# A change to a kernel

A Trainium2 kernel in raw Bass. Each change is traced through the code before it is run; then its result is given, and at the end why.

## The inputs

From the reference program:

~~~python
D_MODEL = 1024
BATCH = 1
SEQ = 512
DEPTH = 2
DEC_BATCH = 8
DEC_SEQ = 8
PAST_LEN = 2048
PAGE_SIZE = 128
N_HEADS = 16
HEAD_DIM = D_MODEL // N_HEADS
KV_HEADS = 2
GROUP = N_HEADS // KV_HEADS
IDX_HEADS = 8
IDX_DIM = 64
TOPK_MAX = 256
WINDOW = 128
N_BUCKETS = 32
MAX_DISTANCE = 128
D_FF = 2688
RMS_EPS = 1e-6
Q_BLOCK = 128
N_A_LAYERS = (DEPTH + 1) // 2
N_B_LAYERS = DEPTH // 2
QW = N_HEADS * HEAD_DIM
KVW = KV_HEADS * HEAD_DIM
A_SPLITS = (QW, QW + KVW, QW + 2 * KVW, QW + 2 * KVW + IDX_HEADS * IDX_DIM,
            QW + 2 * KVW + IDX_HEADS * IDX_DIM + IDX_DIM)
A_IN = A_SPLITS[-1] + IDX_HEADS
B_SPLITS = (QW, QW + KVW)
B_IN = QW + 2 * KVW
NEG = float(np.finfo(np.float32).min)
kernel_name = 'hybrid_dsa_swa_macaron_step'
_drawn_inputs = setup_inputs
def setup_inputs(seed: int = 0) -> dict:
    key = jax.random.key(seed)
    ks = jax.random.split(key, 18)
    n_pages = PAST_LEN // PAGE_SIZE
    n_pool = (5 * DEC_BATCH * n_pages) // 4
    def nrm(k, shape, scale=1.0):
        return jax.random.normal(k, shape, jnp.float32) * scale
    page_table = jax.random.permutation(ks[5], n_pool)[:DEC_BATCH * n_pages].reshape(DEC_BATCH, n_pages).astype(jnp.int32)
    return {
        'x_prompt': nrm(ks[0], (BATCH, SEQ, D_MODEL)),
        'x_sample': nrm(ks[1], (DEC_BATCH, DEC_SEQ, D_MODEL)),
        'cache_kv': nrm(ks[2], (N_A_LAYERS, n_pool, PAGE_SIZE, 2, KV_HEADS, HEAD_DIM)),
        'cache_idx': nrm(ks[3], (N_A_LAYERS, n_pool, PAGE_SIZE, IDX_DIM)),
        'state_win_kv': nrm(ks[4], (N_B_LAYERS, DEC_BATCH, WINDOW, 2, KV_HEADS, HEAD_DIM)),
        'page_table': page_table,
        'rel_bias': nrm(ks[6], (N_BUCKETS, N_HEADS), 0.5),
        'ffn_norm': 1.0 + nrm(ks[7], (DEPTH, 2, D_MODEL), 0.1),
        'ffn_w_gate': nrm(ks[8], (DEPTH, 2, D_MODEL, D_FF), D_MODEL ** -0.5),
        'ffn_w_up': nrm(ks[9], (DEPTH, 2, D_MODEL, D_FF), D_MODEL ** -0.5),
        'ffn_w_down': nrm(ks[10], (DEPTH, 2, D_FF, D_MODEL), D_FF ** -0.5),
        'mix_norm': 1.0 + nrm(ks[11], (DEPTH, D_MODEL), 0.1),
        'a_w_in': nrm(ks[12], (N_A_LAYERS, D_MODEL, A_IN), D_MODEL ** -0.5),
        'a_w_out': nrm(ks[13], (N_A_LAYERS, QW, D_MODEL), QW ** -0.5),
        'b_w_in': nrm(ks[14], (N_B_LAYERS, D_MODEL, B_IN), D_MODEL ** -0.5),
        'b_w_out': nrm(ks[15], (N_B_LAYERS, QW, D_MODEL), QW ** -0.5),
        'b_sinks': nrm(ks[16], (N_B_LAYERS, N_HEADS)),
        'final_norm': 1.0 + nrm(ks[17], (D_MODEL,), 0.1),
    }
def setup_inputs(seed=0):
    import zlib
    import numpy as np
    out = dict(_drawn_inputs(seed))
    spreads = {}
    factors = {'b_sinks': 5.248}
    for name, (base, spread) in spreads.items():
        noise = np.random.default_rng([zlib.crc32(name.encode()), seed]).standard_normal(out[name].shape)
        drawn = base * np.exp(spread * noise) if base else spread * noise
        out[name] = jnp.asarray(drawn.astype(out[name].dtype))
    for name, factor in factors.items():
        out[name] = (out[name] * factor).astype(out[name].dtype)
    return out
~~~

## The kernel

This version passes the check below. Parts that the changes do not touch are left out, as marked.

~~~python
import itertools
import math
from contextlib import ExitStack
import concourse.bass as bass
import numpy as np
from concourse import mybir
F32 = mybir.dt.float32
F32R = mybir.dt.float32r
BF16 = mybir.dt.bfloat16
I32 = mybir.dt.int32
ALU = mybir.AluOpType
ACT = mybir.ActivationFunctionType
# ... lines 13 to 27 left out
HEADS, HD, KVH = 16, 64, 2
GRP = HEADS // KVH
# ... lines 30 to 51 left out
A_CHUNKS, B_CHUNKS = 1 + IH // 2 + 2 + GRP, 2 + GRP
# ... lines 53 to 77 left out
def mixer_memory(sb, L):
# ... lines 79 to 81 left out
    with ExitStack() as c:
        mb(c, "kT", [P, TOK])
        mb(c, "kvtok", [P, NTT, 2 * KVW])
        if L == "A":
# ... lines 86 to 89 left out
        mb(c, "nm", [P, NQT, KVH, GRP])
        mb(c, "rs", [P, NQT, KVH, GRP])
        mb(c, "ri", [P, NQT, KVH, GRP])
        mb(c, "es", [P, KVH, GRP])
        mb(c, "nsink", [P, KVH, GRP])
# ... lines 95 to 105 left out
        if L == "A":
# ... lines 107 to 124 left out
            with ExitStack() as c2:
                mb(c2, "kv0gap", [P, NPG * 2 * KVW])
                mb(c2, "strip", [P, KVH, GRP, 2 * P])
# ... lines 128 to 145 left out
            with ExitStack() as c2:
                mb(c2, "qT", [P, GRP, TOK])
                with ExitStack() as c3:
                    mb(c3, "stripH", [P, KVH, GRP, 2 * P], F32R)
# ... lines 150 to 160 left out
        else:
# ... lines 162 to 165 left out
            mb(c, "qT", [P, GRP, TOK])
            mb(c, "stripL", [P, KVH, GRP, STRIP["B"]], F32R)
            with ExitStack() as c2:
                mb(c2, "stripH", [P, KVH, GRP, STRIP["B"]], F32R)
# ... lines 170 to 173 left out
            mb(c, "striproom", [P, KVH * GRP * STRIP["B"]])
            mb(c, "vT", [P, TOK])
            with ExitStack() as c2:
                mb(c2, "strip", [P, KVH, GRP, STRIP["B"]])
# ... lines 178 to 182 left out
def bass_hybrid_step(nc, io):
    at = layout()
    ctx = ExitStack()
    with ctx:
# ... lines 187 to 250 left out
        both = ("mix_in", "strip_in", "strip_hi", "strip_set", "kvt_ps", "kvt_sb", "vnew_ps", "vnew_sb", "qbd_set", "qk_ps", "nm_set", "p_set",
                "pt_ps", "pt_evac", "pv_ps", "ri_set", "pn_set", "oh_set", "ot_evac", "ktS_ps", "ktS_evac", "qkS_ps", "nmS_set",
                "psS_set", "ptS_ps", "ptS_evac", "pvS_ps", "osS_set", "otS_ps", "otS_evac")
        only = {"A": ("kiw_ps", "kiw_sb", "rep_ps", "wbl_set", "qis_set", "kist_in0", "kist_in1", "kict_ps", "kic_set",
# ... lines 255 to 257 left out
                "B": ("kv_in", "ptnS_evac", "esS_in", "esS_set")}
# ... lines 259 to 267 left out
        def strip_low(L, n):
            if L == "B":
                return mixers[L]["stripL"][:, n, :, :]
            return WSP[low_slots[n]].rearrange("p a c -> p (a c)").rearrange("p (g x) -> p g x", g=GRP)
        def turned_counts(L):
            return list(itertools.accumulate(KVH if key_range(L, i)[1] > 2 * P else 1 for i in ORDER[L] for g in range(GRP)))
# ... lines 274 to 277 left out
        def weights_of(L, u):
            if L == "B":
# ... lines 280 to 303 left out
        def _(sp):
# ... lines 305 to 315 left out
            def cols_of_group(w, g):
                v = w.rearrange("(b p) n -> p b n", p=P)
                def parts(st):
                    d = st[:, :].rearrange("p (b n c) -> p b n c", b=ND, n=KVH)
                    return [(d[:, :, n], v[:, :, (n * GRP + g) * HD:(n * GRP + g + 1) * HD]) for n in range(KVH)]
# ... lines 321 to 339 left out
            def project_out(name, w, first, last):
                n0 = at[name][0]
                v = w.rearrange("(n g d) m -> n d g m", n=KVH, d=HD)
                for t in range(first, last):
                    def parts(st):
                        d = st[:, :].rearrange("p (g c) -> p g c", g=GRP)
# ... lines 346 to 351 left out
            def gather_keys(b):
                for j, page in enumerate(pages_of(b)):
# ... lines 354 to 356 left out
            def gather_last_keys(i):
# ... lines 358 to 361 left out
                for j, page in enumerate(pages):
# ... lines 363 to 365 left out
            def kist(b):
                ms = MS["A"]
# ... lines 368 to 373 left out
                for e in range(HALVES):
                    sp.dma_start(mixers["A"]["kist"][:, b % 2].rearrange("k (r e) d -> k e r d", e=HALVES)[:, e],
                                 kscr[b * NPG + e * NPG // 2:b * NPG + (e + 1) * NPG // 2, :].rearrange(
                                     "r (k d) -> k r d", d=IDIM)).then_inc(ms[f"kist_in{b % 2}"], 16)
            def kv_pages(b):
                ms = MS["A"]
# ... lines 380 to 382 left out
                elif b == 1:
                    sp.wait_ge(ms["maskS_set"], 1)
                    sp.wait_ge(ms["qk_ps"], NQT * GRP)
# ... lines 386 to 389 left out
                for j, page in enumerate(pages):
                    sp.dma_start(mixers["A"][KV_OF[b % KV_SLOTS]][:, j:j + 1, :],
# ... lines 392 to 404 left out
            todo += [cols(w, QW), cols(w, QW + KVW)] + [cols_of_group(w, g) for g in range(GRP)]
            for c, parts in enumerate(todo):
# ... lines 407 to 418 left out
            todo = [cols(w, QW), cols(w, QW + KVW)] + [cols_of_group(w, g) for g in range(GRP)]
            for c, parts in enumerate(todo):
# ... lines 421 to 427 left out
                sp.dma_start(io["y_prompt"][0, t * P:(t + 1) * P, :], ytok[:, t, :]).then_inc(y_out, 16)
        @block.gpsimd
        def _(pool):
            pool.memset(warm[:, 0:1], 0.0).then_inc(w_split, RING)
            pool.memset(warm[:, 1:2], 0.0).then_inc(w_used, RING)
            pool.memset(warm[:, 2:3], 0.0).then_inc(acc_evac, RING)
            pool.memset(warm[:, 3:4], 0.0).then_inc(gh_ready, 1)
            pool.dma_start(identb[:, :], io["c_ident"]).then_inc(identb_in, 16)
            def split(n, i, per, width):
                s = n % RING
                k = 0 if i is None else per * i
                pool.wait_ge(stage_in[s], 32 * (n // RING + 1) + (0 if i is None else 32 * (per // RING) * i))
                pool.wait_ge(w_used, n + 1 + k)
                if i is not None:
                    pool.sem_inc(carried, 1)
                nc.gpsimd.tensor_copy(WSP[s][:, 0, 0:width], WST[s][:, 0:width]).then_inc(w_hi, 1)
                pool.wait_ge(w_hi, n + 1 + k)
                nc.gpsimd.tensor_tensor(WSP[s][:, 1, 0:width], WST[s][:, 0:width],
                                        WSP[s][:, 0, 0:width].bitcast(F32), ALU.subtract).then_inc(w_split, 1)
            def ffn(name):
                n0 = at[name][0]
                with pool.Fori(0, NF // RING) as i:
                    for j in range(2 * RING):
                        split(n0 + j, i, 2 * RING, ND * P)
                with pool.Fori(0, ND) as i:
                    for q in range(RING):
                        split(n0 + GU_CHUNKS + q, i, RING, DB * P)
            def block_diagonal(m, ms):
                pool.wait_ge(acc_evac, at["inA"][1] + A_CHUNKS + RING)
                nc.gpsimd.memset(m["qbd"][:, :, :], 0.0).then_inc(ms["qbd_clear"], 1)
                pool.wait_ge(ms["qbd_clear"], 1)
                for n in range(KVH):
                    h = slice(n * HD, (n + 1) * HD)
                    dst = m["qbd"][h].rearrange("p b (n g t) -> p n g b t", n=KVH, g=GRP)[:, n]
                    nc.gpsimd.tensor_copy(dst, m["qT"][h, :, SEQ:TOK].rearrange("p g (b t) -> p g b t", b=NB))\
                        .then_inc(ms["qbd_set"], 1)
                pool.wait_ge(ms["qbd_set"], KVH)
            ffn("ffn0")
            for c in range(A_CHUNKS):
                split(at["inA"][0] + c, None, 0, ND * (IDIM + IH) if c == 0 else ND * P)
            for n in range(KVH):
                m, ms = mixers["A"], MS["A"]
                pool.wait_ge(ms["strip_hi"], n + 1)
                pool.wait_ge(w_used, used(at["inA"][0] + A_CHUNKS - KVH - 1 + n))
                nc.gpsimd.tensor_tensor(strip_low("A", n), m["strip"][:, n, :, :], m["stripH"][:, n, :, :].bitcast(F32),
                                        ALU.subtract).then_inc(ms["strip_set"], 1)
# ... lines 474 to 489 stand in the diff
                    pool.wait_ge(MS["A"]["pv_ps"], NQT * GRP)
                split(at["outA"][0] + t, None, 0, ND * P)
            ffn("ffn1")
            ffn("ffn2")
            for c in range(B_CHUNKS):
                split(at["inB"][0] + c, None, 0, ND * P)
            for t in range(ND):
                split(at["outB"][0] + t, None, 0, ND * P)
            ffn("ffn3")
        @block.tensor
        def _(pe):
            mm = nc.tensor.matmul
            def mm3(k, slot, b, width, x, first, last):
                c = slice(b * width, (b + 1) * width)
                high, low = WSP[slot][:, 0, c], WSP[slot][:, 1, c]
                front, back, split = acc(k)[0:width, 0:FRONT], acc(k)[0:width, FRONT:TOK], back_parts(k)[0:width]
                mm(front, high, x[:, 0, 0:FRONT], start=first, stop=False)
                mm(split, high, x[:, :, FRONT:TOK], start=first, stop=False)
                mm(front, high, x[:, 1, 0:FRONT], start=False, stop=False)
                mm(back, low, x[:, 0, FRONT:TOK], start=False, stop=last)
                return mm(front, low, x[:, 0, 0:FRONT], start=False, stop=last)
            def square_sums(d):
                pe.wait_ge(sq_done, d + 1)
                for h in range(2):
                    ins = mm(STAT[:, h, 0:HALF], ones[:, :], sq[:, h * HALF:(h + 1) * HALF], start=d == 0,
                             stop=d == ND - 1)
                return ins
            def statistics(e):
                if e == 0:
                    square_sums(ND - 1).then_inc(stat_done, 1)
                    return
                pe.wait_ge(sq_used, 8 * e + 8)
                for h in range(2):
                    ins = mm(STAT[:, h, 0:HALF], ones[:, :], ssum[:, h * HALF:(h + 1) * HALF], start=True, stop=True)
                ins.then_inc(stat_done, 1)
            def project(n, a, i, per, width, fresh=None):
                k = 0 if i is None else per * i
                pe.wait_ge(w_split, n + 1 + RING + k)
                pe.wait_ge(acc_evac, a + 1 + k)
                if fresh is not None:
                    pe.wait_ge(x_upd, 8 * fresh - 1)
                for b in range(ND):
                    if fresh is not None:
                        pe.wait_ge(xl_done, 8 * (fresh - 1) + b + 1)
                    ins = mm3(a, n % RING, b, width, XS[:, :, b, :], b == 0, b == ND - 1)
                ins.then_inc(w_used, 1)
# ... lines 536 to 575 left out
            def y_rows(k):
# ... lines 577 to 580 left out
                for c, d in enumerate(ds):
# ... lines 582 to 618 left out
            def prompt_attention(L, m, ms, aend):
                units = [(r, i, g) for r, i in enumerate(ORDER[L]) for g in range(GRP)]
# ... lines 621 to 623 left out
                def logits(u):
                    r, i, g = units[u]
                    k0, nk = key_range(L, i)
                    if u > 1:
                        pe.wait_ge(ms["p_set"], 2 * (u - 1))
                    masked, w = L == "A" and i > 0, min(nk, 2 * P)
# ... lines 630 to 633 left out
                            mm(PS[u % 2][:, n, 0:nk], identb[:, :], m["pmask"][:, i - 1, 0:nk], start=True, stop=False)
                    if u == 0:
                        pe.wait_ge(ms["strip_set"], KVH)
                    for n in range(KVH):
                        for k, part in enumerate((m["stripH"][:, n], strip_low(L, n))):
                            mm(PS[u % 2][:, n, nk - w:nk + SINK[L]], m["identr"][:, :], part[:, g, 2 * P - w:STRIP[L]],
                               start=k == 0 and not masked, stop=False)
                    for n in range(KVH):
                        h = slice(n * HD, (n + 1) * HD)
                        ins = mm(PS[u % 2][:, n, 0:nk], m["qT"][h, g, i * P:(i + 1) * P], m["kT"][h, k0:k0 + nk],
                                 start=False, stop=True)
                    ins.then_inc(ms["qk_ps"], 1)
                turned = turned_counts(L)
                def transposed(u):
                    r, i, g = units[u]
                    nk = key_range(L, i)[1]
                    for n in range(KVH):
                        pe.wait_ge(ms["pn_set"], 2 * u + n + 1)
                        out, free = turned_place(L, u, n, nk)
                        if free >= 0:
                            pe.wait_ge(ms["pt_evac"], turned[free] if nk <= 2 * P or n else turned[free] - 1)
                        for k in range(nk // P):
                            ins = nc.tensor.transpose(out[:, k * P:(k + 1) * P], m["p"][:, u % 2, n, k * P:(k + 1) * P],
                                                      ident[:, :])
                        if n or nk > 2 * P:
                            ins.then_inc(ms["pt_ps"], 1)
                def values(u):
                    r, i, g = units[u]
                    k0, nk = key_range(L, i)
                    pe.wait_ge(ms["pt_evac"], turned[u])
                    if g % 4 == 0 and r > 0:
                        pe.wait_ge(ms["ot_evac"], 2 * (r - 1) + g // 4 + 1)
                    for k in range(nk // P):
                        for n in range(KVH):
                            ins = mm(bank[6 + g // 4][n * HD:(n + 1) * HD, g % 4 * P:(g % 4 + 1) * P],
                                     m["kvtok"][:, k0 // P + k, KVW + n * HD:KVW + (n + 1) * HD],
                                     weights_of(L, u)[:, n, k, :], start=k == 0, stop=k == nk // P - 1)
                    ins.then_inc(ms["pv_ps"], 1)
                logits(0)
                logits(1)
                for u in range(len(units)):
                    if u + 2 < len(units):
                        logits(u + 2)
                    if u:
                        values(u - 1)
                    transposed(u)
                values(len(units) - 1)
            def paged_sample_attention(m, ms):
                LG = sample_logits
                pe.wait_ge(ms["ot_evac"], 2 * NQT - 1)
                def keys(b, c):
                    pages = KT_TILES[c]
                    pe.wait_ge(ms[f"kv_in{b % KV_SLOTS}{c}"], 16 * len(pages) * (b // KV_SLOTS + 1))
                    if b:
                        pe.wait_ge(ms["ktS_evac"], KT_GROUPS * b + c)
                    elif c == KT_GROUPS - 1:
                        pe.wait_ge(ms["ktS_evac"], 1)
                    bk = bank[6 if b else FIRST_KT_BANKS[c]]
                    for k, j in enumerate(pages):
                        ins = nc.tensor.transpose(bk[:, k * P:(k + 1) * P],
                                                  m[KV_OF[b % KV_SLOTS]][:, j, 0:KVW], ident[:, :])
                    ins.then_inc(ms["ktS_ps"], 1)
                def logits(b, c):
                    pe.wait_ge(ms["ktS_evac"], KT_GROUPS * b + c + 1)
                    if b:
                        pe.wait_ge(ms["psS_set"], PARTS * (b - 1) + c + 1)
                    q, k0 = m["qbd"][:, b, :], c * SEQ
                    half, s0 = divmod(k0, SEGK)
                    mm(LG[:, k0:k0 + SEQ], m["selb"][:, half, b, :], m["maskS"][:, s0:s0 + SEQ], start=True, stop=False)
                    ins = mm(LG[:, k0:k0 + SEQ], q, m["KT"][:, k0:k0 + SEQ], start=False, stop=True)
                    ins.then_inc(ms["qkS_ps"], 1)
                def new_logits():
                    pe.wait_ge(ms["ot_evac"], 2 * NQT)
                    pe.wait_ge(ms["qbd_set"], KVH)
                    pe.wait_ge(ms["maskS_set"], 1)
                    pe.wait_ge(ms["selb_in"], 16)
                    for b in range(NB):
                        at_ = slice(b * NT, (b + 1) * NT)
                        mm(bank[7][:, at_], m["selb"][:, 1, b, :], m["maskS"][:, SEGK:SEGW], start=True, stop=False)
                        ins = mm(bank[7][:, at_], m["qbd"][:, b, :], m["kT"][:, SEQ + b * NT:SEQ + (b + 1) * NT],
                                 start=False, stop=True)
                    ins.then_inc(ms["newS_ps"], 1)
                def weights_transposed(b, k):
                    pe.wait_ge(ms["psS_set"], PARTS * b + k + 1)
                    if PT_GROUPS * b + k > 1:
                        pe.wait_ge(ms["ptS_evac"], PT_GROUPS * b + k - 1)
                    bk = bank[PT_BANKS[(PT_GROUPS * b + k) % 2]]
                    for c, j in enumerate(PT_TILES[k]):
                        w = P if j < NPG else NT
                        ins = nc.tensor.transpose(bk[0:w, c * P:(c + 1) * P], m["ps"][:, j * P:j * P + w], ident[:, :])
                    ins.then_inc(ms["ptS_ps"], 1)
                def values(b, k):
                    pe.wait_ge(ms["ptS_evac"], PT_GROUPS * b + k + 1)
                    if k == 0:
                        pe.wait_ge(ms["newS_set"], 1)
                        if b:
                            pe.wait_ge(ms["otS_evac"], b)
                    for j in PT_TILES[k]:
                        for n in range(KVH):
                            h, rows = slice(n * HD, (n + 1) * HD), slice(0, P if j < NPG else NT)
                            v = m[KV_OF[b % KV_SLOTS]][:, j, KVW + n * HD:KVW + (n + 1) * HD] if j < NPG else \
                                m["vnew"][:, b, h]
                            ins = mm(bank[7][h, PV_AT], v, m["pts"][rows, j, h], start=j == 0, stop=j == NPG)
                    if k == PT_GROUPS - 1:
                        ins.then_inc(ms["pvS_ps"], 1)
                def row_scales(b):
                    pe.wait_ge(ms["riS_set"], b + 1)
                    for n in range(KVH):
                        h = slice(n * HD, (n + 1) * HD)
                        ins = mm(bank[7][h, RI_AT], m["riS"][h, b:b + 1].to_broadcast([HD, HD]), ident[h, h], start=True,
                                 stop=True)
                    ins.then_inc(ms["otS_ps"], 1)
                keys(0, 0)
                keys(0, 1)
                keys(0, 2)
                new_logits()
                logits(0, 0)
                keys(0, 3)
                logits(0, 1)
                logits(0, 2)
                logits(0, 3)
                for b in range(NB):
                    more = b + 1 < NB
# ... lines 757 to 770 left out
            def window_sample_attention(m, ms):
                pe.wait_ge(ms["qbd_set"], 1)
# ... lines 773 to 778 left out
                for k, group in enumerate(LOGIT_GROUPS):
                    pe.wait_ge(ms["ktS_evac"], group[-1] // HALF_B + 1)
                    for c, b in enumerate(group):
# ... lines 782 to 811 left out
            def key_weights(m, ms, a0):
# ... lines 813 to 820 left out
                pe.wait_ge(ms["mix_in"], 16 * N_MIX["A"])
# ... lines 822 to 892 left out
            m, ms = mixers["A"], MS["A"]
# ... lines 894 to 922 left out
            prompt_attention("A", m, ms, aend)
# ... lines 924 to 927 left out
            m, ms = mixers["B"], MS["B"]
# ... lines 929 to 938 left out
            prompt_attention("B", m, ms, aend)
# ... lines 940 to 950 left out
        def _(act):
# ... lines 952 to 1035 left out
            def prompt_attention(L, m, ms, after):
                units = [(r, i, g) for r, i in enumerate(ORDER[L]) for g in range(GRP)]
                turned = turned_counts(L)
                def exps(u):
                    r, i, g = units[u]
                    nk = key_range(L, i)[1] + SINK[L]
# ... lines 1042 to 1048 left out
                def high_part(r, h):
                    i = ORDER[L][r]
                    act.wait_ge(ms["pv_ps"], GRP * r + 4 * h + 4)
# ... lines 1052 to 1054 left out
                for u, (r, i, g) in enumerate(units):
                    if u + 1 < len(units):
                        exps(u + 1)
                    nk = key_range(L, i)[1]
# ... lines 1059 to 1102 left out
            def window_sample_attention(m, ms):
# ... lines 1104 to 1107 left out
                for k, group in enumerate(LOGIT_GROUPS):
                    act.wait_ge(ms["nmS_set"], k + 1)
                    for c, b in enumerate(group):
# ... lines 1111 to 1136 left out
            m, ms = mixers["A"], MS["A"]
# ... lines 1138 to 1184 left out
            copy_rows(m, ms, "A")
# ... lines 1186 to 1192 left out
            for k in range(1, FOUND + 1):
# ... lines 1194 to 1198 left out
            def later_counts(u):
                if u in SIGN_UNITS:
                    count(FOUND + 1 + u)
            prompt_attention("A", m, ms, later_counts)
# ... lines 1203 to 1209 left out
            m, ms = mixers["B"], MS["B"]
# ... lines 1211 to 1228 left out
            copy_rows(m, ms, "B")
# ... lines 1230 to 1233 left out
            prompt_attention("B", m, ms, lambda u: None)
# ... lines 1235 to 1241 left out
        def _(dve):
            tt, stt, ts = nc.vector.tensor_tensor, nc.vector.scalar_tensor_tensor, nc.vector.tensor_scalar
            steps = Steps(dve, dve_step)
            def low(e, d):
                dve.wait_ge(xh_done, 8 * e + d + 1)
                stt(XL[:, d, :], X[:, d, :], gain(norm_of[e], d), XH[:, d, :].bitcast(F32), ALU.mult, ALU.subtract)\
# ... lines 1248 to 1256 left out
            def evacuate(k, rows, dst, factor):
                r, low = rstd[rows, :], back_parts(k)[rows, 1, :]
                if factor == 1.0:
                    steps.mark(tt(dst, acc(k)[rows], r, ALU.mult))
                    steps.mark(tt(low, low, r[:, FRONT:TOK], ALU.mult))
                else:
                    steps.mark(stt(dst, acc(k)[rows], factor, r, ALU.mult, ALU.mult))
                    steps.mark(stt(low, low, factor, r[:, FRONT:TOK], ALU.mult, ALU.mult))
                steps.settle()
                return tt(dst[:, FRONT:TOK], dst[:, FRONT:TOK], low, ALU.add)
            def update(e, scale, aend, used_at, deferred=False):
# ... lines 1268 to 1274 left out
                for d in range(ND):
# ... lines 1276 to 1279 left out
                    steps.done(stt(X[:, d, :], acc(aend + d % 2), scale, X[:, d, :], ALU.mult, ALU.add))
                    back = X[:, d, FRONT:TOK]
                    stt(back, back_parts(aend + d % 2)[:, 1, :], scale, back, ALU.mult, ALU.add)\
# ... lines 1283 to 1289 left out
                    if e == 6 and d == ND - 2:
                        dve.wait_ge(early_ps, 1)
                        ts(early_sum[:, :], Y_SUM[:, 0:NTT], 1.0 / D, EPS, ALU.mult, ALU.add).then_inc(early_set, 1)
            def rms(e):
# ... lines 1294 to 1296 left out
                ts(halves(rstd[:, :]), STAT[:, :, 0:HALF], 1.0 / D, EPS, ALU.mult, ALU.add).then_inc(var_done, 1)
                dve.wait_ge(sd_done, e + 1)
                nc.vector.reciprocal(rstd[:, :], rstd[:, :]).then_inc(rstd_done, 1)
                dve.wait_ge(rstd_done, e + 1)
            def ffn(name):
                n0, a0, e = at[name]
                rms(e - 1)
                with dve.Fori(0, NF // RING) as i:
                    steps.loop(i, 6 * RING)
                    for j in range(RING):
                        k = 2 * RING * i
                        a, n = a0 + 2 * j, n0 + 2 * j
                        g = gs[:, j % 2, :]
                        dve.wait_ge(w_used, used(n) + k)
                        evacuate(a, slice(0, P), g, 1.0).then_inc(acc_evac, 1)
                        dve.wait_ge(w_used, used(n + 1) + k)
                        dve.wait_ge(gh_ready, gh_base(name) + j + RING * i)
                        dve.wait_ge(acc_evac, RING + a + 1 + k)
                        evacuate(a + 1, slice(0, P), us[:, :], 1.0).then_inc(acc_evac, 1)
                        dve.wait_ge(acc_evac, RING + a + 2 + k)
                        dve.wait_ge(silu_done, gh_base(name) + j + RING * i)
                        steps.done(tt(us[:, :], us[:, :], g, ALU.mult))
                        f = bass.ds(i * RING + j, 1)
                        steps.done(nc.vector.tensor_copy(GH[:, f, :].rearrange("p a t -> p (a t)"), us[:, :]))
                        tt(GL[:, f, :].rearrange("p a t -> p (a t)"), us[:, :],
                           GH[:, f, :].rearrange("p a t -> p (a t)").bitcast(F32), ALU.subtract).then_inc(gh_ready, 1)
                steps.end(NF // RING)
                dve.wait_ge(gh_ready, gh_base(name) + NF)
                update(e, 0.5, a0 + GU_CHUNKS, lambda d: used(n0 + GU_CHUNKS + RING * d + RING - 1))
            def project(n, a, outs):
                dve.wait_ge(w_used, used(n))
                dve.wait_ge(acc_evac, RING + a)
                for k, (rows, dst, factor) in enumerate(outs):
                    if k:
                        steps.done(ins)
                    ins = evacuate(a, rows, dst, factor)
                ins.then_inc(acc_evac, 1)
            def block_diagonal(m, ms, aend):
                steps.done(nc.vector.memset(m["qbd"][:, :, :], 0.0))
                dve.wait_ge(acc_evac, aend + RING)
                for n in range(KVH):
                    h = slice(n * HD, (n + 1) * HD)
                    dst = m["qbd"][h].rearrange("p b (n g t) -> p n g b t", n=KVH, g=GRP)[:, n]
                    ins = nc.vector.tensor_copy(dst, m["qT"][h, :, SEQ:TOK].rearrange("p g (b t) -> p g b t", b=NB))
                ins.then_inc(ms["qbd_set"], 1)
            def prompt_attention(L, m, ms, between, after):
                units = [(r, i, g) for r, i in enumerate(ORDER[L]) for g in range(GRP)]
                def factors(u):
# ... lines 1345 to 1355 stand in the diff
                    dve.wait_ge(ms["oh_set"], 2 * r + h + 1)
                    tt(XL[s], bank[6 + h].rearrange("p (g t) -> p g t", g=4), XH[s].bitcast(F32), ALU.subtract)\
                        .then_inc(ms["ot_evac"], 1)
                for u, (r, i, g) in enumerate(units):
                    if g == 0:
                        between(r)
                    nk = key_range(L, i)[1] + SINK[L]
                    dve.wait_ge(ms["qk_ps"], u + 1)
                    nc.vector.tensor_reduce(m["nm"][:, i, :, g], PS[u % 2][:, :, 0:nk], AX, ALU.max, negate=True)\
                        .then_inc(ms["nm_set"], 1)
                    if u:
                        factors(u - 1)
                    if g == 7:
                        low_part(r, 0)
                    if g == 3 and r:
                        low_part(r - 1, 1)
                    after(u)
                factors(len(units) - 1)
                low_part(NQT - 1, 1)
            def paged_sample_attention(m, ms):
                LG = sample_logits
                def maxima(b, c):
                    dve.wait_ge(ms["qkS_ps"], KT_GROUPS * b + c + 1)
                    part = LG[:, c * SEQ:(c + 1) * SEQ]
                    if c == KT_GROUPS - 1:
                        near = part[:, SEQ - P:SEQ]
                        steps.done(tt(near, near, m["biasS"][:, 0:P], ALU.add))
                    steps.mark(nc.vector.tensor_reduce(m["nmP"][:, b, c:c + 1], part, AX, ALU.max, negate=True))
                    if c == KT_GROUPS - 1:
                        steps.settle()
                        nc.vector.tensor_reduce(m["nmS"][:, b:b + 1], m["nmP"][:, b, :], AX, ALU.min)                            .then_inc(ms["nmS_set"], 1)
                def weights(b, k):
                    dve.wait_ge(ms["ptS_ps"], PT_GROUPS * b + k + 1)
                    if b:
                        dve.wait_ge(ms["pvS_ps"], b)
                    bk, tiles = bank[PT_BANKS[(PT_GROUPS * b + k) % 2]], PT_TILES[k]
                    if tiles[0] < NPG:
                        ins = nc.vector.tensor_copy(m["pts"][:, tiles[0]:tiles[-1] + 1, :],
                                                    bk[:, :].rearrange("p (a b) -> p a b", b=P))
                    else:
                        ins = nc.vector.tensor_copy(m["pts"][0:NT, NPG, :], bk[0:NT, 0:P])
                    ins.then_inc(ms["ptS_evac"], 1)
                def outputs(b):
                    dve.wait_ge(ms["otS_ps"], b + 1)
                    at_ = (slice(0, P), slice(0, GRP), slice(SEQ + b * NT, SEQ + (b + 1) * NT))
                    r, o = m["os"][:, 0:HD], m["os"][:, HD:2 * HD]
                    steps.done(nc.vector.tensor_copy(r, bank[7][:, RI_AT]))
                    steps.done(tt(o, bank[7][:, PV_AT], r, ALU.mult))
                    o = o.rearrange("p (g t) -> p g t", g=GRP)
# ... lines 1405 to 1414 left out
                for b in range(NB):
# ... lines 1416 to 1422 left out
                    ri = m["riS"][:, b:b + 1]
                    steps.done(nc.vector.tensor_reduce(m["rsS"][:, b:b + 1], m["rsP"][:, b, :], AX, ALU.add))
                    nc.vector.reciprocal(ri, m["rsS"][:, b:b + 1]).then_inc(ms["riS_set"], 1)
                outputs(NB - 1)
            def window_sample_attention(m, ms):
                for k, group in enumerate(LOGIT_GROUPS):
# ... lines 1429 to 1445 left out
                for half in range(2):
                    dve.wait_ge(ms["pvS_ps"], half + 1)
                    of = slice(half * HALF_B, (half + 1) * HALF_B)
                    tt(m["os"][:, of, :], bank[(4, 0)[half]].rearrange("p (b d) -> p b d", b=HALF_B),
                       m["riS"][:, of].unsqueeze(2).to_broadcast([P, HALF_B, P]), ALU.mult).then_inc(ms["osS_set"], 1)
                for half in range(2):
                    dve.wait_ge(ms["otS_ps"], half + 1)
                    part = []
                    for n in range(KVH):
# ... lines 1455 to 1457 left out
                        high, low = (Z[h, 0:GRP, t0:t0 + HALF_B * NT].rearrange("p g (b t) -> p g b t", b=HALF_B)
                                     for Z in (XH, XL))
                        part.append((src.rearrange("p b (g t) -> p g b t", g=GRP), high, low))
# ... lines 1461 to 1471 left out
            m, ms = mixers["A"], MS["A"]
# ... lines 1473 to 1493 left out
            dve.wait_ge(ms["mix_in"], 16 * N_MIX["A"])
            for e, half in enumerate((lo, hi)):
                ins = tt(rows[e][:, :, :, e, :],
                         bank[5][half, 0:NS].rearrange("p (q j) -> p q j", q=4).unsqueeze(1).to_broadcast([NS, NB, 4, 16]),
                         m["pairm"][half, :, :].rearrange("p b (q j) -> p b q j", q=4), ALU.mult)
            ins.then_inc(ms["wbl_set"], 1)
            dve.wait_ge(ms["kiw_sb"], 1)
            steps.mark(ts(m["wis"][:, :, :], m["kiw"][:, 0:NQT, IDIM:IDIM + IH], IH ** -0.5, None, ALU.mult))
# ... lines 1502 to 1504 left out
            def add_scores(v):
                i, c = 1 + v // 4, v % 4
                dve.wait_ge(ms["rP_set"], v + 1)
                for e in range(2):
                    h = 2 * c + e
                    r, w = m["rP"][:, v % 2, e, 0:(i + 1) * P], m["wis"][:, i, h:h + 1]
                    if h == 0:
                        ins = ts(scp[i], r, w, None, ALU.mult)
                    else:
                        dve.wait_ge(ms["r_usedP"], 2 * v + e)
                        ins = stt(scp[i], r, w, scp[i], ALU.mult, ALU.add)
# ... lines 1516 to 1552 left out
            def odd_scores():
                bits = m["rP"].rearrange("p a b c -> p (a b c)")[:, 0:SEGW].bitcast(I32)
                steps.done(ts(bits, scs[:, :].bitcast(I32), 31, 1, ALU.logical_shift_right, ALU.bitwise_xor))
                steps.done(stt(m["scw"][:, :].bitcast(I32), scs[:, :].bitcast(I32), -2, bits, ALU.bitwise_and, ALU.bitwise_or))
            def count(k):
                if not sign(k):
                    dve.wait_ge(ms["seek_set"], k)
                    ts(m["flags"][:, :], scs[:, :], z.bitcast(F32), None, ALU.is_ge, ALU.add,
                       accum_out=own(k)).then_inc(ms["count_set"], 1)
            def decide(k):
                bit = BITS - 1 - k
                dve.wait_ge(ms["count_set"], k + 1)
                steps.done(nc.vector.stream_shuffle(other(k), own(k), swap))
                if k == 0:
                    steps.done(tt(need, own(k), other(k), ALU.add))
                    steps.done(ts(less, need, float(TOPK_S), -1.0, ALU.is_lt, ALU.mult))
                    ts(z, less, 2 ** (bit - 1) + sign(k + 1), None, ALU.bitwise_xor).then_inc(ms["seek_set"], 1)
                else:
                    limit = 2 * TOPK_S - HALVES * SEGW if sign(k) else TOPK_S
                    steps.done(ts(less, own(k), other(k), float(limit), ALU.add, ALU.is_lt))
                    stt(z, less, bit, zx, ALU.logical_shift_left, ALU.bitwise_xor).then_inc(ms["seek_set"], 1)
                if bit:
                    after = (sign(k + 1) ^ sign(k + 2)) | (2 ** (bit - 2) if bit > 1 else 0)
                    dve.wait_ge(ms["seek_set"], k + 1)
                    steps.done(ts(zx, z, after, None, ALU.bitwise_xor))
# ... lines 1578 to 1580 left out
            def select(i):
                ts(m["pmask"][:, i - 1, 0:(i + 1) * P], scp[i], TAKEN / 2, MASK, ALU.is_gt, ALU.mult)\
# ... lines 1583 to 1596 left out
            outs = [(m["kT"][:, :], 1.0), (m["vT"][:, :], 1.0)] + [(m["qT"][:, g, :], HD ** -0.5) for g in range(GRP)]
            for k, (dst, factor) in enumerate(outs):
# ... lines 1599 to 1601 left out
                if k == len(outs) - FOUND - 1:
                    odd_scores()
                    ts(m["flags"][:, :], scs[:, :], z.bitcast(F32), None, ALU.is_ge, ALU.add,
                       accum_out=own(0)).then_inc(ms["count_set"], 1)
                if k >= len(outs) - FOUND:
# ... lines 1607 to 1618 left out
            def selections(u):
                k = found + u
                if k < BITS - 1:
                    search(k)
                elif k == BITS - 1:
                    decide(k)
                    threshold()
                elif k == BITS:
                    sample_cut()
                elif k == BITS + 1:
# ... lines 1629 to 1631 left out
            def threshold():
                dve.wait_ge(ms["seek_set"], BITS)
                steps.done(ts(zx, z, 0x7F800000, None, ALU.bitwise_and))
                steps.done(ts(level, zx.bitcast(F32), 0.0, None, ALU.is_gt))
                steps.done(tt(top, z.bitcast(F32), level, ALU.mult))
                ts(m["flags"][:, :], scs[:, :], top, None, ALU.is_gt, ALU.add, accum_out=own(BITS))
                ts(scw, scs[:, :], top, None, ALU.is_equal, ALU.add, accum_out=own(BITS, 1)).then_inc(ms["count_set"], 1)
            def sample_cut():
                dve.wait_ge(ms["count_set"], BITS + 1)
                steps.mark(nc.vector.stream_shuffle(m["count"][:, BITS % 2, 1, :], m["count"][:, BITS % 2, 0, :], swap))
                steps.mark(nc.vector.tensor_tensor_scan(rank, scw, scw, 0.0, ALU.add, ALU.max))
                steps.settle()
                steps.done(tt(above, own(BITS), other(BITS), ALU.add))
                steps.done(stt(need, other(BITS, 1), seg, above, ALU.mult, ALU.add))
                steps.done(ts(need, need, -1.0, float(TOPK_S), ALU.mult, ALU.add))
            def sample_mask():
                steps.done(stt(scw, rank, need, scw, ALU.is_le, ALU.mult))
                steps.done(stt(scw, scs[:, :], top, scw, ALU.is_le, ALU.subtract))
                ts(m["maskS"][:, :], scw, MASK, None, ALU.mult).then_inc(ms["maskS_set"], 1)
            prompt_attention("A", m, ms, strips, selections)
# ... lines 1652 to 1656 left out
            m, ms = mixers["B"], MS["B"]
# ... lines 1658 to 1661 left out
            dve.wait_ge(ms["mix_in"], 16 * N_MIX["B"])
            dve.wait_ge(ms["strip_in"], 16 * (1 + HEADS))
            steps.mark(nc.vector.tensor_copy(m["identr"][:, :], ident[:, :]))
            steps.mark(tt(m["strip"][:, :, :, 2 * P], m["nsink"][:, :, :], m["es"][:, :, :], ALU.subtract))
            steps.mark(nc.vector.memset(m["strip"][:, :, :, 2 * P + 1:STRIP["B"]], MASK))
            steps.mark(tt(m["nsinkS"][:, :], m["esS"][:, 0:1], m["nsinkS"][:, :], ALU.subtract))
            steps.mark(tt(m["biasS"][:, :], m["biasS"][:, :], m["wmS"][:, :], ALU.add))
            for g in range(GRP):
                project(n0 + 2 + g, a0 + 2 + g, [(both, m["qT"][:, g, :], HD ** -0.5)])
                n, step = divmod(g, 3)
                if n < KVH:
                    strip, strip_hi, strip_lo = m["strip"][:, n, :, :], m["stripH"][:, n, :, :], strip_low("B", n)
                    far = strip[:, :, 0:P]
                    if step == 0:
                        steps.done(tt(far, far, m["wm"][:, :].unsqueeze(1).to_broadcast([P, GRP, P]), ALU.add))
                    elif step == 1:
                        steps.done(nc.vector.tensor_copy(strip_hi, strip))
                    else:
                        tt(strip_lo, strip, strip_hi.bitcast(F32), ALU.subtract).then_inc(ms["strip_set"], 1)
            def after(u):
                if u == 2:
                    block_diagonal(m, ms, a0 + B_CHUNKS)
            prompt_attention("B", m, ms, lambda i: None, after)
            window_sample_attention(m, ms)
            n1, _, e = at["outB"]
            update(e, 1.0, a0 + B_CHUNKS, lambda d: used(n1 + d), deferred=True)
            ffn("ffn3")
            dve.wait_ge(x_upd, 8 * 6 + ND)
            ts(us[:, :], X[:, ND - 1, :], gain(6, ND - 1), None, ALU.mult).then_inc(fin_x, 1)
            dve.wait_ge(early_set, 1)
            dve.wait_ge(late_ps, 1)
            stt(rtok[:, :], Y_SUM[:, NTT:2 * NTT], 1.0 / D, early_sum[:, :], ALU.mult, ALU.add).then_inc(rtok_var, 1)
            dve.wait_ge(rtok_sd, 1)
            nc.vector.reciprocal(rtok[:, :], rtok[:, :]).then_inc(rtok_set, 1)
            dve.wait_ge(rtok_set, 1)
            dve.wait_ge(fin_sb, 2 * NTT)
            dve.wait_ge(last_ps, 1)
            for t in range(NQT):
                if t < DVE_ROWS:
                    ts(ytok[:, t, 0:D - P], ytok[:, t, 0:D - P], rtok[:, t:t + 1], None, ALU.mult)
                ts(ytok[:, t, D - P:D], Y_LAST[:, t // 4, t % 4 * P:t % 4 * P + P], rtok[:, t:t + 1], None, ALU.mult)\
                    .then_inc(y_set, 1)
DVE_ROWS = 3
PROMPT_DOTS = (NQT - 1) * IH // 2
SAMPLE_DOTS = HALVES * NB
INDEX_ORDER = [("prompt", 0)]
for _k in range(SAMPLE_DOTS):
    INDEX_ORDER += [("prompt", _k + 1)] * (_k + 1 < PROMPT_DOTS) + [("sample", _k)]
KV_SLOTS = 3
# ... lines 1711 to 1717 stand in the diff
def key_range(L, i):
    first = 0 if L == "A" else max(0, i - 1) * P
    return first, (i + 1) * P - first
KT_TILES = [list(range(NPG))[k:k + 4] for k in range(0, NPG, 4)]
PT_TILES = [list(range(NPG + 1))[k:k + 4] for k in range(0, NPG + 1, 4)]
KT_GROUPS, PT_GROUPS = len(KT_TILES), len(PT_TILES)
PARTS = PAST // SEQ + 1
KV_OF = ("kv0", "kv2", "kv1")
FIRST_KT_BANKS, PT_BANKS = (6, 5, 4, 6), (4, 5)
PV_AT, RI_AT = slice(P, P + HD), slice(2 * P, 2 * P + HD)
def constants():
    p, c = np.arange(P)[:, None], np.arange(P)[None, :]
    coef = np.zeros((NBUCK + 1, GW), np.float32)
    half = NBUCK // 2
    for m in range(GW):
        n = 2 * P - 1 - m
        if n < 0:
            coef[NBUCK, m] = 1.0
            continue
        log = np.log(np.float32(max(n, 1)) / np.float32(half)) / np.float32(math.log(MAXD / half))
        bucket = n if n < half else min(half + int(log * np.float32(NBUCK - half)), NBUCK - 1)
        coef[bucket, m] += 1.0
        coef[NBUCK - 1, m] -= 1.0
    rep = np.zeros((P, P), np.float32)
    pairm = np.zeros((P, NB, NS), np.float32)
    selb = np.zeros((P, HALVES, NB, P), np.float32)
    segment, sample = p % 32 // 16, p // 32 * 16 + p % 16
    new = np.arange(NT)[None, :]
    tailm = np.where(segment == 0, TAKEN, np.where(new > sample % NT, MASK, 0.0))
    for bb in range(2):
        for h in range(IH):
            for t in range(NT):
                row = bb * 64 + h * NT + t
                rep[IDIM + h, row] = 1.0
                for b in range(NB):
                    pairm[row, b, b * NT + t] = np.float32(IH ** -0.5)
    for b in range(NB):
        for row in range(P):
            for half in range(HALVES):
                s = b * NT + row % NT
                selb[s // 16 * 32 + half * 16 + s % 16, half, b, row] = 1.0
    return {
        "c_ident": np.eye(P, dtype=np.float32), "c_coef": coef, "c_rep": rep,
        "c_pairm": pairm.reshape(P, -1), "c_selb": selb.reshape(P, -1),
        "c_cmask": np.where(c > p, MASK, 0.0).astype(np.float32),
        "c_wmask": np.where(c < p, MASK, 0.0).astype(np.float32),
        "c_tailm": np.concatenate([tailm, segment], axis=1).astype(np.float32),
# ... lines 1765 to 1767 left out
N_MIX = {"A": 4, "B": 6}
# ... lines 1769 to 1787 left out
~~~

## The check

Each version is built for the chip and then run in the instruction-level simulator with its race detector on. The run must end, and the outputs must be finite and agree with the reference within bounds. A version can fail by a data race, a semaphore race, a deadlock, NaN or inf, wrong values, a read of memory that it has not written, or a refusal by the build. The simulator fills memory that was never written with NaN and refuses most reads of bytes that still belong to an earlier tile.

## Change 1, to the kernel above

~~~diff
--- before.py
+++ after.py
@@ -474,16 +474,7 @@
             pool.dma_start(mixers["A"]["selb"].rearrange("s h b r -> s (h b r)"), io["c_selb"])\
                 .then_inc(MS["A"]["selb_in"], 16)
             m, ms = mixers["A"], MS["A"]
-            for u, (i, g) in enumerate((i, g) for i in ORDER["A"] for g in range(GRP)):
-                pool.wait_ge(ms["ri_set"], u + 1)
-                for n in range(KVH):
-                    if u or n:
-                        pool.wait_ge(ms["pn_set"], 2 * u + n)
-                    p = m["p"][:, u % 2, n, 0:key_range("A", i)[1]]
-                    nc.gpsimd.tensor_scalar(p, p, m["ri"][:, i, n, g:g + 1], None, ALU.mult).then_inc(ms["pn_set"], 1)
-                if u == 1:
-                    pool.wait_ge(ms["pn_set"], 4)
-                    block_diagonal(m, ms)
+            block_diagonal(m, ms)
             pool.wait_ge(MS["A"]["pn_set"], 2 * NQT * GRP)
             for t in range(ND):
                 if t < RING and (at["outA"][0] + t) % RING == (at["inA"][0] + A_CHUNKS - 1) % RING:
@@ -1345,11 +1336,10 @@
                     r, i, g = units[u]
                     dve.wait_ge(ms["p_set"], 2 * (u + 1))
                     nc.vector.reciprocal(m["ri"][:, i, :, g], m["rs"][:, i, :, g]).then_inc(ms["ri_set"], 1)
-                    if L == "B":
-                        dve.wait_ge(ms["ri_set"], u + 1)
-                        for n in range(KVH):
-                            p = m["p"][:, u % 2, n, 0:key_range(L, i)[1]]
-                            ts(p, p, m["ri"][:, i, n, g:g + 1], None, ALU.mult).then_inc(ms["pn_set"], 1)
+                    dve.wait_ge(ms["ri_set"], u + 1)
+                    for n in range(KVH):
+                        p = m["p"][:, u % 2, n, 0:key_range(L, i)[1]]
+                        ts(p, p, m["ri"][:, i, n, g:g + 1], None, ALU.mult).then_inc(ms["pn_set"], 1)
                 def low_part(r, h):
                     i = ORDER[L][r]
                     s = (slice(0, P), slice(4 * h, 4 * h + 4), slice(i * P, (i + 1) * P))
@@ -1711,7 +1701,7 @@
 SINK = {"A": 0, "B": 2}
 STRIP = {L: 2 * P + SINK[L] for L in "AB"}
 ORDER = {"A": (3, 2, 1, 0), "B": (3, 2, 1, 0)}
-BITS, FOUND, SIGN_UNITS = 32, 9, range(14, 21)
+BITS, FOUND, SIGN_UNITS = 32, 7, range(0, 24, 2)
 SIGNED = (*range(1, FOUND + 1), *(FOUND + 1 + u for u in SIGN_UNITS))
 HALF_B = NB // 2
 LOGIT_GROUPS = [list(range(NB))[k:k + 3] for k in range(0, NB, 3)]
~~~

### Trace

1. The hunks in order.
   - Pool, after the `selb` load. The loop over `u` that multiplied `m["p"][:, u % 2, n, ...]` by `m["ri"]` and raised `pn_set` goes away. So does its `pool.wait_ge(ms["pn_set"], 4)`. `block_diagonal(m, ms)` is now called directly. Touched: `p`, `ri`, `qbd`, `qT`, `ri_set`, `pn_set`, `qbd_clear`, `qbd_set`.
   - Vector, `factors(u)`. The `L == "B"` guard goes, so mixer A also waits for `ri_set` and issues two `ts` on `p`.
   - Constants. `FOUND` goes from 9 to 7 and `SIGN_UNITS` from 14..20 to 0, 2, ..., 22. Through them change `SIGNED`, the placement of `odd_scores()`, and who executes each `count(k)`.

2. Does `pn_set` still reach every value waited for? In A, `factors(u)` runs for u = 0..31: `factors(u - 1)` inside the loop, and `factors(len(units) - 1)` after it. Each call adds 2, so unit 0 gives 1 and 2, unit 15 gives 31 and 32, and unit 31 gives 63 and 64. Tensor waits `2 * u + n + 1`, at most 64. Pool's remaining wait is `2 * NQT * GRP` = 2·4·8 = 64. All are met, by Vector alone, so the count has one incrementing engine. Closed by the call after the loop.

3. Is the scalar operand fresh? `reciprocal(...)` writes `m["ri"][:, i, :, g]` and raises `ri_set`, and the next `ts` reads a [P,1] slice of it. The Trainium skill's Vector page warns that a same-engine read-after-write of a [P,1] scalar is stale without a semaphore. The new unconditional `dve.wait_ge(ms["ri_set"], u + 1)` stands between them. `ri_set` has one increment per unit, so u + 1 identifies this one. The operands are SBUF `p` in place and SBUF `ri`, legal on Vector. The two `ts` of one unit touch different n, so they need no mutual wait.

4. Is `p` written and free at the right moments? `factors(u)` waits `p_set` at 2(u+1), so both exponentials of unit u are done. Tensor's `transposed(u)` waits `pn_set` before it reads `p`. Scalar's reuse of half u % 2 by unit u + 2 is in omitted lines; it would have to follow the transposes, which now follow Vector's writes instead of Pool's. The multiply-to-transpose link is unchanged in strength, so that reuse closes as far as printed.

5. Is there a cycle in the unit pipeline? First trip:
   - Vector does nm(0), then `selections(0)`.
   - On trip 1 it does nm(1), `factors(0)`, then `selections(1)`.
   - Scalar issues `exps(1)` in trip 0. That needs nm(1), which Vector emits after `selections(0)`.
   - Tensor's `logits(2)` needs `p_set` 2, which `exps(0)` gives, and `transposed(0)` needs `factors(0)`, which needs only `p_set` 2.

   For a middle trip u = 15, `factors(14)` needs `p_set` 30, from `exps(14)`, issued by Scalar in trip 13. No edge returns to Vector's later work.

6. Now the search. With `FOUND` = 7, `SIGNED` is 1..7 plus 8, 10, ..., 30. The omitted definition of `found` is taken at its evident role as the number done before the units. Then `selections(u)` handles k = 7 + u, and `later_counts(u)` performs count 8 + u on Scalar for even u.
   - u = 0: `decide(7)` needs `count_set` 8, the count of k = 7, made in Scalar's `for k in range(1, FOUND + 1)`. It raises `seek_set` to 8, which Scalar's count 8 awaits after `exps(1)`.
   - u = 1: Vector has already emitted nm(1) and `factors(0)` before `decide(8)` waits for `count_set` 9. So Scalar can finish its trip 0 work and reach count 8.
   - u = 22: Scalar counts k = 30, and Vector awaits it at u = 23 as `count_set` 31.
   - u = 24: k = 31, `decide(31)` and `threshold()`. u = 25 is `sample_cut()`. u = 26 is k = BITS + 1. There are 32 units, so the chain fits with five to spare.

7. Could the new even units deadlock with `low_part`? At g == 7 and g == 3, Vector waits for `oh_set` from Scalar's `high_part`. A Scalar count in trip u awaits `selections(u)`. Even u means g is 0, 2, 4 or 6, so that same Vector trip contains no `low_part`. The g == 7 and g == 3 trips come later in Vector's order, and their signed counts belong to neighbouring trips. Vector's trip 7 needs `pv_ps` 4, which rests on `values(3)` at Tensor trip 4, long supplied. The exact Scalar trip of `high_part` is omitted; the printed lines show no cycle.

8. Can `count_set` be met by the wrong increment, now that executors alternate? Vector's count 9 follows `decide(8)`, which waited for 9, Scalar's increment. Scalar's count 10 waits `seek_set` 10, raised by `decide(9)`, which waited for count 9's increment. Each increment is ordered behind the previous one. The same chain orders `own(k)` against its next user of the same parity. Closed by `dve.wait_ge(ms["count_set"], k + 1)`.

9. Do alternating signs spoil the threshold? The top bit of `z` takes in `sign(k)`, and `after` toggles it by `sign(k+1) ^ sign(k+2)`.
   - `decide(0)` puts in `sign(1)`. `decide(7)` then makes z for k = 8, signed.
   - Its `after` has `sign(8) ^ sign(9)`, which is not 0, so k = 9 is unsigned. The next toggle makes k = 10 signed again.
   - Could the OR with `2 ** (bit - 2)` clash? No: that power never reaches the top bit; it falls to 1 at bit = 2, k = 29. There `sign(30)` is set and `sign(31)` is 0. The old set 24..30 also contained 30 and not 31, so this last step is numerically identical.
   - At k = 28 the value becomes `sign(30)` | 2, distinct bits, and k = 29 enters unsigned.
   - `limit` also follows `sign(k)`. The search yields the same threshold.

10. `odd_scores()` moves. `len(outs)` = 10, so it runs at k = 0 before and k = 2 now, with searches at k = 3..9, seven of them. It writes `rP` and `scw`, later than before, near the projection of `qT[:, 0]`. Does `rP` share bytes with `vT` or `qT`? The allocation of `rP` and the order inside the loop body are left out. `scw` is still last read by Scalar at k = 30, which `count_set` 31 covers before `threshold()` overwrites it. The sharing question stays open without a printed conflict.

11. `block_diagonal` now starts before unit 0. Its reads of `qT` columns SEQ:TOK need every A projection evacuated, and `pool.wait_ge(acc_evac, at["inA"][1] + A_CHUNKS + RING)` states exactly that. The copies follow the memset through `qbd_clear`. The Pool cores are not ordered by program order, and this wait covers it. `qbd_set` reaches KVH = 2 for `new_logits`. Does `qbd` lie on bytes still read early in the attention? Its allocation is left out. The removed dependence on `ri_set` 2 would have covered such a reader, and the new one would not. No printed line shows one.

12. Pool's output-weight splits overwrite slots holding `strip_low`. `pn_set` 64 still implies `p_set` 64 and so all 32 `qk_ps`, hence all strip reads finished. The slot also needed by `values` keeps `pv_ps`.

13. Weighing. Counts, signs, the scalar read and the pipeline all close. The riskiest new access is the early `qbd` memset: its data side is closed by the `acc_evac` wait, while its placement in memory is not visible. Next is the later `rP` scratch write. The forecast is a pass, with the residual risk a race over shared bytes.

Verdict before the run: it passes the check (chance of passing: 70 in 100).

### Result

The version failed with a data race.

~~~text
RaceCondition: Single-core race (core 0)
WRITE(KTA) without proper synchronization with prior op READ(qTA) which is Pool instruction #183, but this WRITE is only synchronized with Pool instructions through #180.
Prior Instruction I-3114 :  PL TensorCopy wait:S[qbd_clearA]>=1 out=[dt.float32@qbdA_set:[[1024, 64], [8, 8], [128, 8], [1, 8]]] in=[dt.float32@qTA_set+512:[[4608, 64], [576, 8], [1, 64]]]  update:S[qbd_setA]++1
Current Instruction I-12127 : ACT Activation wait:S[ktS_psA]>=2 out=[dt.float32@KTA_set+512:[[2048, 128], [1, 512]]] in=[dt.float32@psum_set+2560:[[4096, 128], [1, 512]], 0, 1, 0] func=ActivationFunctionType.Copy  update:S[ktS_evacA]++1
~~~

## Trying a fix

The current write is Scalar's copy into `KT`, waiting only `ktS_ps` 2; the prior read is Pool's `qT` copy in `block_diagonal`. The two buffers evidently share bytes. That write is ordered after Pool only through #180, the read is #183. Before the change Pool copied `qT` between its `pn_set` 4 and 5, so `transposed(2)`, waiting for 5, put Tensor and everything behind it after the copy. Change 1 moved `pn_set` to Vector, so it no longer carries Pool's progress. `keys(0, 1)` raises `ktS_ps` 2 before `new_logits()` waits for `qbd_set`. A repair can restore that edge in Tensor. A wait only ahead of `keys` would be too late for `kv_pages(1)`, whose printed gate includes `qk_ps` 32 and which likely also reuses old bytes. Unit 2's transpose is the original place.

~~~diff
--- before.py
+++ after.py
@@ -639,4 +639,6 @@
                     r, i, g = units[u]
                     nk = key_range(L, i)[1]
+                    if L == "A" and u == 2:
+                        pe.wait_ge(ms["qbd_set"], KVH)
                     for n in range(KVH):
                         pe.wait_ge(ms["pn_set"], 2 * u + n + 1)
~~~

In A, `qbd_set` reaches exactly 2 when both Pool copies are done. Tensor then raises `pt_ps`, later `qk_ps` and all `ktS_ps` behind them. Pool needs only evacuated projections and its own memset, both independent of unit 2, so no cycle arises. Mixer B is excluded, and no count changes. A second fault later in the sample path, hidden by this early stop, remains the main risk; the restored edge covers the orders formerly reached through `pn_set` 5. Chance of passing: 87 in 100.

The patched version passed the check.

The run confirms that the added wait closes the race; the patched version was not run on a chip. For the reported race this is more order than needed: unit 2's transposes now wait for Pool's copies, though the write of `KT` comes only after the prompt units. A wait ahead of all `keys` would cover each write of `KT` that waits for `ktS_ps`, as the reported one does; the lines that write `KT` are left out. "would be too late for `kv_pages(1)`" is unproven: it guesses that its destination shares `qT`'s bytes, which no printed line shows.

## Why change 1 failed

The rule is in the check's message, and the Trainium skill's overview agrees: engines run independently, and only semaphores order them. Before the change, `block_diagonal` ended in `pool.wait_ge(ms["qbd_set"], KVH)` before Pool's next `pn_set`, so all that Tensor did after the prompt came after the copies. On a chip nothing enforces the order either, but the copies wait for no unit of the prompt attention and the write comes after nearly all of it, so actual damage is unlikely (not run).

The trace in hindsight. Step 11 went wrong. It checked when `qT` is complete and asked whether `qbd` covers bytes that others still read, but never who overwrites `qT` after the Pool copies. Step 2 counted `pn_set` correctly, yet treated it only as a count, not as the carrier of Pool's progress. Step 13 took the memset for the riskiest new access and let the `acc_evac` wait close its data side. That wait shows only that `qT` is complete, not that its bytes stay in place until the Pool copies have read them, so the forecast of a pass fails. Step 5's finding of no cycle in the pipeline is not refuted.

The printed code gave the warning. `mb(c2, "qT", [P, GRP, TOK])` sits in an inner `ExitStack`, so its bytes can be reused. In the failing version, the calls `keys(0, 0)`, `keys(0, 1)`, `keys(0, 2)`, `new_logits()` put three `ktS_ps` increments before the first wait for `qbd_set`.

The questions of step 10 (`rP`) and step 11 (the early memset) concern lines the patched version also has; the check reported no fault there. The recounts of steps 6 and 8 hold, and so does step 9's finding of the same threshold.

To carry over. When a semaphore's increments move to another engine, list what its waits also proved about the old engine's earlier reads. For each such read, find the wait that now precedes the first reuse of the bytes, not merely the first use of the result.
